# A change to a kernel

A Trainium2 kernel in Tile. Each change is traced through the code before it is run; then its result is given, and at the end why.

## The inputs

From the reference program:

~~~python
D_MODEL = 2048
BATCH = 1
SEQ = 256
DEPTH = 2
GRID_W = 64
CTX_LEN = 256
N_MIXERS = 3
EXPAND = 2
D_BRANCH = EXPAND * D_MODEL
FNET_GROUPS = 16
FNET_GROUP_DIM = D_BRANCH // FNET_GROUPS
ATTN_HEAD_DIM = 64
ATTN_Q_HEADS = D_BRANCH // ATTN_HEAD_DIM
ATTN_KV_HEADS = 8
ATTN_GROUP = ATTN_Q_HEADS // ATTN_KV_HEADS
WINDOW = 128
ATTN_BLOCK = 128
ROPE_BASE = 10000.0
GMLP_CHUNK = 128
GMLP_GROUPS = 16
GMLP_GROUP_DIM = D_BRANCH // GMLP_GROUPS
EPS = 1e-6
NEG_INF = -1e30
kernel_name = 'hybrid_fnet_swa_gmlp_prefix_dit'
_drawn_inputs = setup_inputs
def setup_inputs(seed: int = 0) -> dict:
    key = jax.random.key(seed)
    ks = jax.random.split(key, 18)
    n_of = [len(range(m, DEPTH, N_MIXERS)) for m in range(N_MIXERS)]
    kvw2 = 2 * ATTN_KV_HEADS * ATTN_HEAD_DIM
    def nrm(k, shape, s):
        return jax.random.normal(k, shape, jnp.float32) * s
    return {
        'x': nrm(ks[0], (BATCH, SEQ, D_MODEL), 1.0),
        'c': nrm(ks[1], (BATCH, D_MODEL), 1.0),
        'ctx': nrm(ks[2], (BATCH, CTX_LEN, D_MODEL), 1.0),
        'c_ctx': nrm(ks[3], (D_MODEL,), 1.0),
        'norm_g': 1.0 + nrm(ks[4], (DEPTH, D_MODEL), 0.02),
        'ada_w': nrm(ks[5], (DEPTH, D_MODEL, 3 * D_MODEL), 0.5 * D_MODEL ** -0.5),
        'ada_b': nrm(ks[6], (DEPTH, 3 * D_MODEL), 0.02),
        'w_out': nrm(ks[7], (DEPTH, D_BRANCH, D_MODEL), D_BRANCH ** -0.5),
        'fnet_w_in': nrm(ks[8], (n_of[0], D_MODEL, 2 * D_BRANCH), D_MODEL ** -0.5),
        'fnet_w_mix': nrm(ks[9], (n_of[0], FNET_GROUPS, FNET_GROUP_DIM, FNET_GROUP_DIM), FNET_GROUP_DIM ** -0.5),
        'attn_w_in': nrm(ks[10], (n_of[1], D_MODEL, 2 * D_BRANCH + kvw2), D_MODEL ** -0.5),
        'attn_sink': nrm(ks[11], (n_of[1], ATTN_Q_HEADS), 0.5),
        'gmlp_w_in': nrm(ks[12], (n_of[2], D_MODEL, 3 * D_BRANCH), D_MODEL ** -0.5),
        'gmlp_w_s': nrm(ks[13], (n_of[2], GMLP_GROUPS, GMLP_CHUNK, GMLP_CHUNK), GMLP_CHUNK ** -0.5),
        'gmlp_b_s': 1.0 + nrm(ks[14], (n_of[2], GMLP_GROUPS, GMLP_CHUNK), 0.02),
        'gmlp_ln_g': 1.0 + nrm(ks[15], (n_of[2], D_BRANCH), 0.02),
        'gmlp_ln_b': nrm(ks[16], (n_of[2], D_BRANCH), 0.02),
        'final_g': 1.0 + nrm(ks[17], (D_MODEL,), 0.02),
    }
def setup_inputs(seed=0):
    import zlib
    import numpy as np
    out = dict(_drawn_inputs(seed))
    spreads = {}
    factors = {'ctx': 4.084, 'norm_g': 8.0, 'ada_b': 4.499, 'attn_sink': 8.0, 'final_g': 2.823}
    for name, (base, spread) in spreads.items():
        noise = np.random.default_rng([zlib.crc32(name.encode()), seed]).standard_normal(out[name].shape)
        drawn = base * np.exp(spread * noise) if base else spread * noise
        out[name] = __import__('jax').numpy.asarray(drawn.astype(out[name].dtype))
    for name, factor in factors.items():
        out[name] = (out[name] * factor).astype(out[name].dtype)
    return out
~~~

## The kernel

This version passes the check below. Parts that the changes do not touch are left out, as marked.

~~~python
from contextlib import ExitStack, contextmanager, nullcontext
import numpy as np
import concourse.bass as bass
import concourse.tile as tile
from concourse import mybir
from concourse._compat import with_exitstack
from concourse.masks import make_identity
F32 = mybir.dt.float32
F32R = mybir.dt.float32r
F16 = mybir.dt.float16
AF = mybir.ActivationFunctionType
ALU = mybir.AluOpType
AX = mybir.AxisListType
P = 128
D = 2048
KT = D // P
DB = 4096
NB = DB // P
# ... lines 19 to 26 left out
def tile_dit(ctx: ExitStack, tc: tile.TileContext, a: dict, out: bass.AP):
# ... lines 28 to 30 left out
    rawp = ctx.enter_context(tc.tile_pool(name="raw", bufs=3))
    wsp = ctx.enter_context(tc.tile_pool(name="ws", bufs=6))
# ... lines 33 to 38 left out
    def raw(src, q=None):
        t = rawp.tile([P, D], F32, tag="raw", name="raw")
# ... lines 41 to 44 left out
    def act(dt=F32):
        return actp.tile([P, 512], dt, tag="act", name="act")
# ... lines 47 to 55 left out
        h = wsp.tile([P, 1024], F32R, tag="ws", name="wh")
        l = wsp.tile([P, 1024], F32R, tag="ws", name="wl")
# ... lines 58 to 76 left out
    def bits(dst, src, *ops):
        ops = [(c, op) for op, c in ops] + [(None, None)]
        kw = dict(op0=ops[0][1])
        if ops[1][1] is not None:
# ... lines 81 to 108 left out
    def split16(t, i, up):
        w = wsp.tile([P, 2, 1024], F16, tag="ws", name="wf")
# ... lines 111 to 120 left out
    def rsqrt(pool, src, w, tag, ahead=None, high=None):
# ... lines 122 to 124 left out
        if ahead is None:
# ... lines 126 to 132 left out
        if high is not None:
# ... lines 134 to 161 left out
        m = wsp.tile([P, 8, 127], F32, tag="ws", name="wm")
        fold_end[0] = V.tensor_tensor(m, v[:, :, 0, :], v[:, :, 1, :], op=ALU.subtract).ins
        if g < 2:
            t = wsp.tile([P, 8, 127], F32, tag="ws", name="wp")
# ... lines 166 to 194 left out
    with tc.tile_pool(name="st", reuse_waits="tile", bufs=1, side="right") as st:
# ... lines 196 to 214 left out
        ring = [["raw", -1] for _ in range(3)] + [["raw2", -1], ["raw2", 0]] + [["raw3", -1] for _ in range(2)]
        def raw_st(src, until, slots=7, kind=None):
            slot = min([r for r in ring[:slots] if kind in (None, r[0])], key=lambda r: r[1])
# ... lines 218 to 268 left out
                hl = [wsp.tile([P, 1024], F32R, tag="ws", name=n_) for n_ in ("xh", "xl")]
# ... lines 270 to 334 left out
        def fill_pe(n):
            for _ in range(n):
# ... lines 337 to 343 left out
        def opening_step(p):
# ... lines 345 to 351 left out
            us_ = units.get(p, ())
            fl = fills.get(p, (4, 4))
# ... lines 354 to 358 left out
            elif us_:
                for k in us_:
                    dft_unit(k, (0,))
            elif fl[0]:
# ... lines 363 to 380 left out
            elif p > 6 and fl[1]:
# ... lines 382 to 409 left out
            mt = wsp.tile([P, 2, GD], F32, tag="ws", name="mt")
# ... lines 411 to 436 left out
        wsr = wsp.tile([P, 512], F32, tag="ws", name="wsr")
# ... lines 438 to 450 left out
        spw = wsp.tile([P, 1024], F32R, tag="ws", name="spw")
# ... lines 452 to 485 left out
            l = wsp.tile([P, 8, 127], F32R, tag="ws", name=f"w{nm}l")
            h = wsp.tile([P, 8, 127], F32R, tag="ws", name=f"w{nm}h")
# ... lines 488 to 494 left out
            m = wsp.tile([P, 8, 127], F32, tag="ws", name="wm")
# ... lines 496 to 538 left out
    fd = [dram.tile([P, 512], F32, name=f"fd{b}") for b in range(NB)]
# ... lines 540 to 560 left out
    for g in range(G):
        for j in {13: (8, 9), 14: (10, 11)}.get(g, (g - 5,) if 5 <= g < 13 else ()):
# ... lines 563 to 583 left out
        elif g == 4:
# ... lines 585 to 591 left out
        elif g > 4:
# ... lines 593 to 608 left out
        elif g > 2:
# ... lines 610 to 631 left out
        elif 2 < g < G - 1:
            part(parts[:1])
        elif g == G - 1:
# ... lines 635 to 683 left out
    def ada_jobs():
# ... lines 685 to 703 left out
                                wf = wsp.tile([P, 1024], F32, tag="ws", name="wa")
# ... lines 705 to 710 left out
        while True:
# ... lines 712 to 726 left out
    def scan_loads1(n):
        for j in [next(scans1) for _ in range(n)]:
# ... lines 729 to 735 left out
    def scan_sums():
        while pend:
            t, c = pend.pop(0)
            S.activation(t, t, AF.Square, accum_out=c)
    def scan_loads(n):
        for j in [next(scans) for _ in range(n)]:
# ... lines 742 to 763 left out
    with tc.tile_pool(name="yp", reuse_waits="tile", bufs=32) as ypool:
        ys = []
        for b in range(NB):
            y = ypool.tile([P, 512], F32, tag="y", name="y")
            ys.append(y)
        hs = []
        hs_end = [None] * 3
        def make_hs(k):
            xt = act()
            hs_end[2] = nc.gpsimd.dma_start(xt, a["xT"][:, k, :]).ins
            hl = actp.tile([P, 1024], F16, tag="act", name="act")
# ... lines 775 to 784 left out
        def y_split0(i):
            for j in range(2):
                k = i % 16 * 2 + j
                if k < 28:
                    if i < 16:
                        t = (ypool if k > 1 else actp).tile([P, 1024], F16, tag="y" if k > 1 else "act", name="y")
# ... lines 791 to 796 left out
                last_cast[0] = S.activation(h, ys[k], AF.Copy, scale=up).ins
                last_sub[0] = V.scalar_tensor_tensor(l, ys[k], up, h if k < 28 else h.bitcast(F32), op0=ALU.mult, op1=ALU.subtract).ins
                yy[i, j] = (h, l)
        if True:
            def z_out(b, o, dn):
                y = ys[b]
# ... lines 803 to 807 left out
                if b >= 4:
                    with tc.issue_after(hs_end[0]) if b < 8 else nullcontext():
                        for _ in range(0 if b in (12, 20) else 1):
                            next(ada)
            zt, sc, sb = {}, {}, {4 + i: as_b(nrm[:, 38 + 2 * i : 40 + 2 * i]) for i in range(2)}
            def z_load(b):
                if b < NB:
# ... lines 815 to 817 left out
            o4 = [psum() for _ in range(4)]
# ... lines 819 to 835 left out
            for b in range(4):
                with tc.issue_after(last_dma[0]):
                    nc.sync.dma_start(ys[b], fd[b])
# ... lines 839 to 841 left out
            for b in range(4, NB):
                t, (up_, dn_) = zt.pop(b), sc.pop(b)
                w = [split16(t, i, up_) for i in range(2)]
                with tc.issue_after(last_cast[0]):
                    for i in [i for i in ysq if i < b - 1]:
                        S.activation(ysq.pop(i), ys[i], AF.Square, accum_out=scn[:, 80 + i : 81 + i])
                    scan_sums()
                z_load(b + 2)
                with tc.issue_after(last_dma[0]):
                    nc.sync.dma_start(ys[b], fd[b])
                o = psum()
                for k in range(KT):
                    if k == 1 and b + 1 < NB:
# ... lines 855 to 921 left out
        for i in range(32):
            sw, kg = i // 16, i % 16
            if kg == 0:
                o = [psum() for _ in range(8)]
# ... lines 926 to 929 left out
            if i < 14:
                scan_loads({6: 1, 7: 1, 8: 1, 9: 1}.get(i, 2))
            scan_loads1(w_rate.get(i, 0))
# ... lines 933 to 940 left out
            elif i == 31:
# ... lines 942 to 953 left out
            with tc.issue_after(last_sub[0]):
                for _ in range(ada_rate.get(i, 1)):
                    next(ada)
            edge = kg in (0, 15)
            for j, b in [(j, b) for b in range(8) for j in range(2)] if edge else [(j, b) for j in range(2) for b in range(8)]:
# ... lines 959 to 965 left out
                with tc.issue_after(st_end[0]) if last else nullcontext():
                    e = mm3(o[b], w[j][0][:, q], w[j][1][:, q], *yy[i, j], kg + j == 0, kg * 2 + j == NB - 1)
# ... lines 968 to 1001 left out
    r_ps = [psum()[:, 0:N] for _ in range(2)]
# ... lines 1003 to 1025 left out
    with tc.tile_pool(name="h1", reuse_waits="tile", bufs=12) as h1p:
        hz, zx = [], []
        v01, vs = [], []
        dsc = h1p.tile([P, 8], F32, name="dsc", bufs=1)
        ksc = h1p.tile([P, 7], F32, name="ksc", bufs=1)
        kx, ku, hdn = (ksc[:, c : c + 1] for c in (4, 5, 6))
        sqs1 = h1p.tile([P, 8, 2], F32, name="sqs1", bufs=1)
        ident16 = h1p.tile([P, P], F16, name="ident16", bufs=1)
        S.copy(ident16, ident)
        kT = []
        with tc.tile_pool(name="kvp", reuse_waits="tile", bufs=2) as kvp:
# ... lines 1037 to 1039 left out
            for k in range(KT):
                if k % 2 == 0:
                    zx.append(h1p.tile([P, 1024], F16, tag="h1", name="hzx"))
                z2 = zx[k // 2][:, k % 2 * 512 : k % 2 * 512 + 512], kvp.tile([P, 512], F16, tag="hz", name="hz", bufs=16)
# ... lines 1044 to 1069 left out
            def loads2(n):
                for j in [next(scans1) for _ in range(n)]:
# ... lines 1072 to 1074 left out
            o = [[psum() for _ in range(2)] for _ in range(4)]
# ... lines 1076 to 1131 left out
            dn = [actp.tile([P, 4, 2, 64], F32, tag="act", name="dn") for _ in range(2)]
            for i in range(2):
                V.tensor_scalar(dn[i].bitcast(I32), ex[:, i * N : (i + 1) * N].rearrange("p (h d) -> p h d", d=64).unsqueeze(2).broadcast_to([P, 4, 2, 64]), 23, None, op0=ALU.logical_shift_left)
            for tb in range(4):
                t = vs[tb][0]
                va = actp.tile([P, 8, P], F16, tag="act", name="v")
# ... lines 1138 to 1142 left out
        def layer1_f32(sl):
            xt = [sl.tile([P, D], F32, name=f"xt{tb}") for tb in range(2)]
            hT = sl.tile([P, KT, N], F32, name="hT")
            yT = sl.tile([P, NB, N], F32, name="yT")
# ... lines 1147 to 1156 left out
                n = rawp.tile([P, D], F32, tag="raw", name="raw")
# ... lines 1158 to 1164 left out
                pT = wsp.tile([P, 4, N], F32, tag="ws", name="pT")
# ... lines 1166 to 1171 left out
                    S.activation(p, o, AF.Exp, bias=m[:, 0:1], scale=-1.0, accum_out=m[:, 1:2])
                    S.activation(m[:, 2:3], m[:, 0:1], AF.Exp, bias=sink[:, h : h + 1])
                    V.scalar_tensor_tensor(m[:, 1:2], m[:, 1:2], 1.0 / PS, m[:, 2:3], op0=ALU.mult, op1=ALU.add)
                    V.reciprocal(m[:, 1:2], m[:, 1:2])
                    V.tensor_scalar(p, p, m[:, 1:2], 1.0 / PS, op0=ALU.mult, op1=ALU.mult)
                    o = psum()
                    for kb in range(4):
                        PE.transpose(o[:, kb * P : (kb + 1) * P], p[:, kb * P : (kb + 1) * P], ident)
                    S.copy(pT[:, :, tb * P : (tb + 1) * P], o.rearrange("p (k c) -> p k c", k=4))
                for kb in range(4):
                    PE.matmul(oo, v[:, kb], pT[:, kb], start=kb == 0, stop=kb == 3)
            for hk in range(8):
                oq = [psum() for _ in range(2)]
                for kg in range(4):
                    w = raw(a["wq"][hk, kg])
                    for k in range(kg * 4, kg * 4 + 4):
                        for tb in range(2):
                            PE.matmul(oq[tb], hT[:, k, tb * P : (tb + 1) * P], w[:, k % 4 * 512 : k % 4 * 512 + 512], start=k == 0, stop=k == KT - 1)
                qT = wsp.tile([P, 4, N], F32, tag="ws", name="qT")
                for tb in range(2):
                    qr = act()
                    roped(qr, oq[tb], tb, actp, "act", tab=tab)
                    o = psum()
                    for j in range(4):
                        PE.transpose(o[:, j * P : (j + 1) * P], qr[:, j * P : (j + 1) * P], ident)
                    S.copy(qT[:, :, tb * P : (tb + 1) * P], o.rearrange("p (j c) -> p j c", j=4))
                two = actp.tile([P, 4, 2, 64], F32, tag="act", name="two")
                for i in range(2):
                    V.tensor_copy(two[:, :, i], kv[0][:, :, hk * 64 : hk * 64 + 64])
                o = psum()
                for t in range(4):
                    PE.transpose(o[:, t * P : (t + 1) * P], two[:, t].rearrange("p i c -> p (i c)"), ident)
                kT = act()
                S.copy(kT, o)
                for j in range(4):
                    b = hk * 4 + j
                    oo, oz = psum()[:, 0:N], psum()[:, 0:N]
                    for hh in range(2):
                        r = slice(hh * 64, hh * 64 + 64)
                        head(2 * b + hh, r, qT[:, j], kT, kv[1][:, :, hk * 64 : hk * 64 + 64], oo[r])
                    w = raw(a["wz1"][b])
                    for k in range(KT):
                        PE.matmul(oz, w[:, k * P : (k + 1) * P], hT[:, k], start=k == 0, stop=k == KT - 1)
                    t = act()[:, 0:N]
                    S.activation(t, oz, AF.Tanh, scale=0.5)
                    V.scalar_tensor_tensor(t, t, 1.0, oz, op0=ALU.add, op1=ALU.mult)
                    V.scalar_tensor_tensor(yT[:, b], oo, 0.5, t, op0=ALU.mult, op1=ALU.mult)
            row = raw(gated.broadcast_to([P, D]))
            for nm, kn, c0, cn in (("wo1a", 4, 0, 1), ("wo1b", 2, 512, 2), ("wo1c", 4, 1536, 1)):
                o = [[psum() for _ in range(cn)] for _ in range(2)]
                for kg in range(NB // kn):
                    w = wsp.tile([P, 1024], F32, tag="ws", name="w"), wsp.tile([P, 1024], F32, tag="ws", name="w")
                    for i in range(2):
                        nc.sync.dma_start(w[i], a[nm][kg][:, i * 1024 : i * 1024 + 1024])
                    for k in range(kg * kn, kg * kn + kn):
                        for tb in range(2):
                            for c in range(cn):
                                q = (k % kn * cn + c) * 512
                                PE.matmul(o[tb][c], yT[:, k, tb * P : (tb + 1) * P], w[q // 1024][:, q % 1024 : q % 1024 + 512], start=k == 0, stop=k == NB - 1)
                for tb in range(2):
                    for c in range(cn):
                        q = slice(c0 + c * 512, c0 + c * 512 + 512)
                        t = act()
                        V.tensor_tensor(t, o[tb][c], row[:, q], op=ALU.mult)
                        V.tensor_tensor(xt[tb][:, q], xt[tb][:, q], t, op=ALU.add)
            row = raw(a["fg"].broadcast_to([P, D]))
            for tb in range(2):
                n = rawp.tile([P, D], F32, tag="raw", name="raw")
                S.activation(n, xt[tb], AF.Square, accum_out=s1[:, tb : tb + 1])
                V.scalar_tensor_tensor(xt[tb], xt[tb], rsqrt(sl, s1[:, tb : tb + 1], 1, f"t{tb}"), row, op0=ALU.mult, op1=ALU.mult)
                nc.sync.dma_start(out[tb * P : (tb + 1) * P], xt[tb])
        y1 = []
        raw1, fin = [None], []
        oA, kg1, yh = [], [0], []
        with tc.tile_pool(name="at", reuse_waits="tile", bufs=2) as at:
            kk, qq, obs, szs = {}, {}, {}, {}
# ... lines 1248 to 1258 stand in the diff
            uw, uy, ub, dn1 = (yq[:, c : c + 1] for c in (22, 23, 24, 25))
            def y_sums(n):
                while ynext[0] < n:
                    j = ynext[0]
                    ynext[0] += 1
                    S.activation(act(), y1[j], AF.Square, accum_out=yq[:, j : j + 1])
            def out_scale():
                o = psum()
                for c, i, st in ((0, 16, True), (0, 17, False), (1, 18, True)):
                    PE.matmul(o[:, c : c + 1], ones.broadcast_to([P, P]), yq[:, i : i + 1], start=st, stop=i > 16)
                V.tensor_scalar(yq[:, 28:30], o[:, 0:2], 2.0**-70, None, op0=ALU.max)
                V.tensor_scalar(yq[:, 20:22].bitcast(I32), yq[:, 28:30].bitcast(I32), 24, 23, op0=ALU.logical_shift_right, op1=ALU.logical_shift_left)
                V.tensor_scalar(yq[:, 22:24].bitcast(I32), yq[:, 20:22].bitcast(I32), -1.0, 204.0 * 2**23, op0=ALU.mult, op1=ALU.add)
                V.tensor_tensor(ub, uw, uy, op=ALU.mult)
                V.tensor_scalar(dn1.bitcast(I32), yq[:, 20:21].bitcast(I32), yq[:, 21:22].bitcast(I32), -27.0 * 2**23, op0=ALU.add, op1=ALU.add)
            yf = {}
            def y_half(j):
                t = (h1p if j < 8 else fin[0]).tile([P, 1024], F16, tag="h1" if j < 8 else "yf", name="yf", bufs=12 if j < 8 else 4)
                S.activation(t[:, 0:512], y1[j], AF.Copy, scale=uy)
                V.scalar_tensor_tensor(t[:, 512:1024], y1[j], uy, t[:, 0:512], op0=ALU.mult, op1=ALU.subtract)
                for i in range(2):
                    yf[j * 2 + i] = t[:, i * N : i * N + N], t[:, 512 + i * N : 512 + i * N + N]
            def y_parts(k):
                return yf[k] if k < 24 else (yh[k][:, 0:N], yh[k][:, N : 2 * N])
            def w_scaled(t, i):
                h, l = (wsp.tile([P, 1024], F32R, tag="ws", name=n_) for n_ in ("wh", "wl"))
                src = t[:, i * 1024 : (i + 1) * 1024]
                last_cast[0] = S.activation(h, src, AF.Copy, scale=ub).ins
# ... lines 1287 to 1293 stand in the diff
                return r
            turned = [None, None]
            def k_turn(hp):
                o = psum()
                for tb in range(4):
                    PE.transpose(o[:, tb * P : (tb + 1) * P], kr[tb][:, hp * P : (hp + 1) * P], ident)
                t = act()
                S.activation(t, o, AF.Copy, scale=ku)
                kT.append(t)
            def d_turn(half):
                o = psum()
                for j in range(4):
                    PE.transpose(o[:, j * P : (j + 1) * P], dn[half][:, j].rearrange("p c d -> p (c d)"), ident)
                V.tensor_scalar(dsc[:, half * 4 : half * 4 + 4], o[:, 0::P], dnk, dnk, op0=ALU.mult, op1=ALU.mult)
            def prep_kk(hk):
                kkh = at.tile([P, 512], F16, tag="kkh", name="kkh")
                kkl = at.tile([P, 512], F16, tag="kkl", name="kkl")
                b = (hk % 2) * 64
                src = kT[hk // 2][b : b + 64, :]
                for c in (0, 64):
                    S.copy(kkh[c : c + 64, :], src)
                for c in (0, 64):
                    (GP if hk else V).tensor_tensor(kkl[c : c + 64, :], src, kkh[b : b + 64, :], op=ALU.subtract)
                kk[hk] = (kkh, kkl)
            def q_squares(hk, oq):
                sq = at.tile([P, 2, 3], F32, tag="sq", name="sq")
                qt = at.tile([P, 8, 2, P], F16, tag="qt", name="qt")
                qq[hk] = qt, sq[:, :, 2]
                qw[hk] = oq, sq, [act(), act()]
                for tb in range(2):
                    S.activation(act(), oq[tb], AF.Square, scale=dnk, accum_out=sqs1[:, hk, tb : tb + 1])
            def q_scale(hk):
                x, up, sc = (qw[hk][1][:, :, c] for c in range(3))
                V.tensor_scalar(x, sqs1[:, hk], 2.0**-70, None, op0=ALU.max)
                V.tensor_scalar(x.bitcast(I32), x.bitcast(I32), 24, 23, op0=ALU.logical_shift_right, op1=ALU.logical_shift_left)
                V.tensor_scalar(up.bitcast(I32), x.bitcast(I32), -1.0, 204.0 * 2**23, op0=ALU.mult, op1=ALU.add)
                V.tensor_scalar(sc.bitcast(I32), x.bitcast(I32), kx.bitcast(I32), -30.0 * 2**23 - 2.0**31, op0=ALU.add, op1=ALU.add)
            def q_rope(hk, tb):
                roped(qw[hk][2][tb], qw[hk][0][tb], tb, actp, "act")
            def q_high(hk, tb):
                f = fqs[hk, tb] = actp.tile([P, 1024], F16, tag="act", name="fq")
                S.activation(f[:, 0:512], qw[hk][2][tb], AF.Copy, scale=qw[hk][1][:, tb, 1:2])
            def q_parts(hk, tb):
                qt, qr, up = qq[hk][0], qw[hk][2][tb], qw[hk][1][:, tb, 1:2]
                f = fqs.pop((hk, tb))
                V.scalar_tensor_tensor(f[:, 512:1024], qr, up, f[:, 0:512], op0=ALU.mult, op1=ALU.subtract)
                if hk:
                    nc.sync.dma_start_transpose(qt[:, :, tb, :], f)
                else:
                    pe_turn(qt, f, tb)
            def pe_turn(ft, f, tb):
                o = pp.tile([P, 8, P], F16, tag="ps", name="ps")
                for j in range(8):
                    pe_last[0] = PE.transpose(o[:, j, :], f[:, j * P : (j + 1) * P], ident16).ins
                return (S.copy if tb == 0 else V.tensor_copy)(ft[:, :, tb, :], o).ins
            pe_last, chain = [None], {}
            @contextmanager
            def in_order():
                traced = nc.cur_bb.bb.instructions
                n = len(traced)
                yield
                for i in traced[n:]:
                    if i.engine in (last_cast[0].engine, last_sub[0].engine, sp_engine):
# ... lines 1357 to 1375 stand in the diff
                    return at.tile([P, w], dt, tag="wx", name="wx", bufs=2)
                return wsp.tile([P, w], dt, tag="ws", name="wf")
            def cast(r):
                if r < len(srcs):
                    j = r % 4 if r < 8 else (r - 8) % 5
                    if j < 4:
                        parts = [(wtile(j, D, F16), wtile(j, D, F16), slice(0, D))]
                    else:
                        parts = [(actp.tile([P, 1024], F16, tag="act", name="wa"), actp.tile([P, 1024], F16, tag="act", name="wa"), slice(c, c + 1024)) for c in (0, 1024)]
                    for h, _, q in parts:
                        last_cast[0] = S.activation(h, rt[r][:, q], AF.Copy, scale=upk).ins
                    wt[r] = parts
            def sub_part(h, l, src):
                last_sub[0] = V.scalar_tensor_tensor(l, src, upk, h, op0=ALU.mult, op1=ALU.subtract).ins
            def sub(r, i=None):
                if r < len(srcs):
                    w = wt[r]
                    if i is None:
                        for h, l, q in w:
                            sub_part(h, l, rt[r][:, q])
                    else:
                        c = slice(i * 1024, i * 1024 + 1024)
                        h, l = w[i][0:2] if len(w) > 1 else (t[:, c] for t in w[0][0:2])
                        sub_part(h, l, rt[r][:, c])
                    if i != 0:
                        load(r + 3)
            def o_split(u):
                n = ulist[u][1]
                h, l = (wtile(n, 1024, F32R) for _ in range(2))
                split(h, l, rt[len(srcs) + n // 2][:, n % 2 * 1024 : n % 2 * 1024 + 1024])
                wt["o", n] = h, l
                if n % 2:
                    load(len(srcs) + n // 2 + 3)
            def emit_unit(p):
                if p >= len(ulist):
                    return
                kind, n, i = ulist[p]
                with tc.issue_after(pe_last[0]) if pe_last[0] else nullcontext():
                    if kind == "o":
                        if n == 0:
                            oA.extend([psum(), psum()])
                        h, l = wt.pop(("o", n))
                        for j in range(2):
                            pe_last[0] = o1_step(n * 2 + j, oA, *(t[:, j * 512 : (j + 1) * 512] for t in (h, l)))
                        return
                    w = wt[p // 2]
                    h, l = (t[:, 0:1024] if len(w) > 1 else t[:, p % 2 * 1024 : p % 2 * 1024 + 1024] for t in w[p % len(w)][0:2])
                    if kind == "q":
                        if i == 0:
                            oq_[n] = [psum(), psum()]
                        for j in range(2):
                            k = i * 2 + j
                            q = slice(j * 512, (j + 1) * 512)
                            for tb in range(2):
                                t = hz[k][0]
                                pe_last[0] = mm3(oq_[n][tb], t[:, tb * P : (tb + 1) * P], t[:, N + tb * P : N + (tb + 1) * P], h[:, q], l[:, q], k == 0, k == KT - 1)
                    else:
                        if (n % 2, i) == (0, 0):
                            oz_[n // 2] = psum()
                        o = oz_[n // 2][:, n % 2 * N : n % 2 * N + N]
                        for k in range(i * 8, i * 8 + 8):
                            q = slice((k % 8) * P, (k % 8 + 1) * P)
                            t = hz[k][0]
                            pe_last[0] = mm3(o, h[:, q], l[:, q], t[:, 0:N], t[:, N : 2 * N], k == 0, k == KT - 1)
            def gate(m):
                th = at.tile([P, 512], F32, tag="th", name="th", bufs=3)
                S.activation(th, oz_[m], AF.Tanh, scale=hdn)
                V.scalar_tensor_tensor(th, th, 1.0, oz_.pop(m), op0=ALU.add, op1=ALU.mult)
                szs[m] = th
            def emit_y(m):
                y1.append(act())
                V.scalar_tensor_tensor(y1[m], obs.pop(m), dsc[:, m // 2 : m // 2 + 1], szs.pop(m), op0=ALU.mult, op1=ALU.mult)
            def stage_s(b):
                hk, j = b // 4, b % 4
                kkh, kkl = kk[hk]
                qt, sc = qq[hk]
                pt = {}
                mx, sm, es = (at.tile([P, 2, 2], F32, tag=n_, name=n_) for n_ in ("mx", "sm", "es"))
                so = {}
                for tb in range(2):
                    for hh in range(2):
                        so[hh, tb] = psum()
                    for n, (jj, kx_) in enumerate(((j, kkh), (4 + j, kkh), (j, kkl))):
                        for hh in range(2):
                            r = slice(hh * 64, hh * 64 + 64)
                            pe_last[0] = PE.matmul(so[hh, tb], qt[r, jj, tb, :], kx_[r, :], start=n == 0, stop=n == 2).ins
                    for hh in range(2):
                        o = so[hh, tb]
                        V.tensor_tensor_reduce(o, o, mask[:, tb, :], sc[:, tb : tb + 1], nsink[:, 2 * b + hh : 2 * b + hh + 1], ALU.add, ALU.min, mx[:, hh, tb : tb + 1])
                for tb in range(2):
                    for hh in range(2):
                        pt[hh, tb] = at.tile([P, 512], F32, tag="p", name="p", bufs=4)
                        S.activation(pt[hh, tb], so[hh, tb], AF.Exp, bias=mx[:, hh, tb : tb + 1], scale=-1.0, accum_out=sm[:, hh, tb : tb + 1])
                for hh in range(2):
                    S.activation(es[:, hh], mx[:, hh], AF.Exp, bias=sink[:, 2 * b + hh : 2 * b + hh + 1])
                yield
                V.scalar_tensor_tensor(sm, sm, 1.0 / PS, es, op0=ALU.mult, op1=ALU.add)
                V.reciprocal(sm, sm)
                yield
                ft = [at.tile([P, 8, 2, P], F16, tag="ft", name="ft", bufs=4) for _ in range(2)]
                fs = {}
                for tb in range(2):
                    for hh in range(2):
                        if b < 31:
                            f = at.tile([P, 1024], F16, tag="f", name="f", bufs=4)
                        else:
                            f = actp.tile([P, 1024], F16, tag="act", name="f")
                            fs[hh, tb] = f
                        s1 = sm[:, hh, tb : tb + 1]
                        fa = S.activation(f[:, 0:512], pt[hh, tb], AF.Copy, scale=s1).ins
                        f_last[:] = fa, V.scalar_tensor_tensor(f[:, 512:1024], pt[hh, tb], s1, f[:, 0:512], op0=ALU.mult, op1=ALU.subtract).ins
                        if b < 31:
                            nc.sync.dma_start_transpose(ft[hh][:, :, tb, :], f)
                yield ft, fs
            def stage_o(blk, pair):
                hk = blk // 4
                if blk % 2 == 0:
                    obs[blk // 2] = psum()
                oo = obs[blk // 2][:, blk % 2 * N : blk % 2 * N + N]
                steps = [(kb, c, j) for kb in range(4) for c, j in ((0, kb), (64, kb), (0, 4 + kb))]
                for n, (kb, c, j) in enumerate(steps):
                    for hh, ft in enumerate(pair):
                        pe_last[0] = PE.matmul(oo[hh * 64 : hh * 64 + 64, :], v01[kb][:, hk, c : c + 64], ft[:, j, :, :].rearrange("p t q -> p (t q)"), start=n == 0, stop=n == len(steps) - 1).ins
            qw, fqs = {}, {}
            for r in range(3):
                load(r)
            for r in range(7):
                cast(r)
                sub(r)
                emit_unit(r * 2)
                if r == 1:
                    for hp in range(4):
                        k_turn(hp)
                if r == 2:
                    for half in range(2):
                        d_turn(half)
                    with tc.issue_after(last_cast[0]):
                        prep_kk(0)
                emit_unit(r * 2 + 1)
                if r == 3:
                    q_squares(0, oq_[0])
                    q_rope(0, 0)
                    q_scale(0)
                    q_rope(0, 1)
            for tb in range(2):
                q_high(0, tb)
                q_parts(0, tb)
# ... lines 1523 to 1535 stand in the diff
                            st_ = stage_s(b)
# ... lines 1537 to 1550 stand in the diff
                    elif p + 4 < len(ulist) :
                        o_split(p + 4)
                    if b < 32:
# ... lines 1554 to 1565 stand in the diff
                        cast(ahead[0])
# ... lines 1567 to 1580 stand in the diff
                    if b % 2 and 4 < b < 28:
                        y_sums(min((b - 3) // 2, 12))
                    for u in range(2, 4 if b < 32 else 1):
                        emit_unit(p + u)
                    if b == 29:
                        with tc.issue_after(pe_last[0]):
                            out_scale()
                    if b:
                        ft, fs = pts.pop(b - 1)
                        if fs:
                            with tc.issue_after(pe_last[0]):
                                for (hh, tb), f in fs.items():
                                    turned[tb] = pe_turn(ft[hh], f, tb)
                            emit_unit(p + 1)
                        with tc.issue_after(pe_last[0]):
                            stage_o(b - 1, ft)
                    if b == 32:
                        for u in range(p + 2, len(ulist)):
                            emit_unit(u)
# ... lines 1600 to 1606 stand in the diff
            nc.gpsimd.dma_start(gbc, gated.broadcast_to([P, D]))
            x2 = [[], []]
            def x2_load(c):
                for tb in range(2):
                    x2[tb].append(act())
                    nc.gpsimd.dma_start(x2[tb][c], x1d[tb, :, c * 512 : (c + 1) * 512])
            x2_load(0)
            fg = fp.tile([P, D], F32, name="fg")
            nc.gpsimd.dma_start(fg, a["fg"].broadcast_to([P, D]))
            ss = fp.tile([P, 9], F32, name="ss")
            sum_end = [None]
            def evac(tb, cb, o, c0=0, c1=512, col=None, square=True):
                col = tb * 4 + cb if col is None else col
                q, qx = slice(cb * 512 + c0, cb * 512 + c1), slice(c0, c1)
                t, x = act()[:, 0 : c1 - c0], x2[tb][cb][:, qx]
                V.tensor_tensor(t, o[:, qx], gbc[:, q], op=ALU.mult)
                sum_end[0] = V.tensor_tensor(x, x, t, op=ALU.add).ins
                if square:
                    S.activation(t, x, AF.Square, accum_out=ss[:, col : col + 1])
# ... lines 1626 to 1632 stand in the diff
                S.activation(gbc[:, 512:], gbc[:, 512:], AF.Copy, scale=dn1)
                for tb in range(2):
                    evac(tb, 0, oA[tb])
            smp = [act() for _ in range(2)]
            for d, w in zip(smp, (a["wq"].rearrange("h g p c -> p (h g) c"), a["wz1"].rearrange("n p c -> p n c"))):
                nc.gpsimd.dma_start(d.rearrange("p (n c) -> p n c", c=16), w[:, :, 0:16])
            def check():
                m = fp.tile([P, 64], F32, name="wm")
                c = fp.tile([P, 4], F32, name="ck")
                for i, d in enumerate(smp):
                    S.activation(d, d, AF.Square)
                    V.tensor_reduce(m[:, i * 32 : i * 32 + 32], d.rearrange("p (n c) -> p n c", c=16), axis=AX.X, op=ALU.add)
                for j in range(12, 16):
                    S.activation(act(), y1[j], AF.Square, accum_out=yq[:, j : j + 1])
                V.tensor_reduce(c[:, 0:1], yq[:, 0:16], axis=AX.X, op=ALU.add)
                V.tensor_reduce(c[:, 1:2], sqs1.rearrange("p h t -> p (h t)"), axis=AX.X, op=ALU.add)
                V.tensor_tensor(c[:, 0:1], c[:, 0:1], c[:, 1:2], op=ALU.add)
                V.tensor_scalar(c[:, 0:1], c[:, 0:1], 0.0, 0.0, op0=ALU.mult, op1=ALU.is_equal)
                o = psum()
                PE.matmul(o[:, 0:64], ones.broadcast_to([P, P]), m, start=True, stop=True)
                PE.matmul(o[:, 64:65], ones.broadcast_to([P, P]), c[:, 0:1], start=True, stop=True)
                V.tensor_reduce(c[:, 2:3], o[:, 0:64], axis=AX.X, op=ALU.min)
                V.tensor_scalar(c[:, 2:3], c[:, 2:3], upk, upk, op0=ALU.mult, op1=ALU.mult)
                V.tensor_scalar(c[:, 3:4], o[:, 64:65], float(P), None, op0=ALU.is_equal)
                V.scalar_tensor_tensor(fine, c[:, 2:3], 2048.0, c[:, 3:4], op0=ALU.is_ge, op1=ALU.mult)
            o = [[psum() for _ in range(2)] for _ in range(2)]
            for kg in range(16):
                if kg == 2:
                    first_rest()
                t = raw(a["wo1b"][kg])
                with tc.issue_after((turned if kg else f_last)[0]), tc.issue_after((turned if kg else f_last)[1]):
                    w = [split16(t, i, uw) if kg < 12 else w_scaled(t, i) for i in range(2)]
                if kg + 3 < 12:
                    with tc.issue_after(last_cast[0]), tc.issue_after(last_sub[0]):
                        y_half(kg + 3)
                if kg in (3, 5, 7):
                    x2_load(kg // 2)
                for j in range(2):
                    k = kg * 2 + j
                    wh, wl = w[j]
                    for tb in range(2):
                        for c in range(2):
                            q = slice(c * 512, (c + 1) * 512)
                            mm3(o[tb][c], *(t[:, tb * P : (tb + 1) * P] for t in y_parts(k)), wh[:, q], wl[:, q], k == 0, k == NB - 1)
            for tb in range(2):
                for c in range(2):
                    evac(tb, 1 + c, o[tb][c])
            o = [psum() for _ in range(2)]
            def step(k, tb, wh, wl, q=slice(0, 512), first=0, last=NB - 1):
                mm3(o[tb][:, q], *(t[:, tb * P : (tb + 1) * P] for t in y_parts(k)), wh[:, q], wl[:, q], k == first, k == last)
            def finish(tb):
                s2, v, t2, r = (fp.tile([P, 1], F32, tag=n_, name=n_, bufs=2) for n_ in ("s2", "fv", "ft", "fr"))
                n = 3 + tb
                with tc.issue_after(sum_end[0]):
                    V.tensor_reduce(s2, ss[:, tb * 4 : tb * 4 + n], axis=AX.X, op=ALU.add)
                V.tensor_scalar(s2, s2, D * EPS, None, op0=ALU.add)
                last = ss[:, tb * 4 + n : tb * 4 + n + 1]
                GP.tensor_tensor(v, last, s2, op=ALU.add)
                GP.tensor_tensor(r, v, mhalf[:, 0:1], op=ALU.pow)
                V.tensor_tensor(t2, r, r, op=ALU.mult)
                V.scalar_tensor_tensor(t2, t2, -0.5 * D**0.5, v, op0=ALU.mult, op1=ALU.mult)
                V.scalar_tensor_tensor(r, t2, 1.5 * D**0.5, r, op0=ALU.add, op1=ALU.mult)
                wide = rawp.tile([P, D], F32, tag="raw", name="wide")
                for c, c0, c1 in ((2, 0, 256), (0, 0, 512), (2, 256, 512), (3, 0, 512), (1, 0, 512)):
                    t = x2[tb][c][:, c0:c1]
                    q = slice(c * 512 + c0, c * 512 + c1)
                    if c == 3:
                        V.scalar_tensor_tensor(wide[:, q], t, r, fg[:, q], op0=ALU.mult, op1=ALU.mult)
                        q = slice(1280, D)
                        t = wide[:, q]
                    elif c == 2:
                        o_ = wide[:, q] if c0 else t
                        V.tensor_scalar(o_, t, r, None, op0=ALU.mult)
                        if c0:
                            continue
                    else:
                        S.activation(t, t, AF.Copy, scale=r)
                    (nc.scalar if tb and c == 1 else nc.sync).dma_start(out[tb * P : (tb + 1) * P, q], t)
            held = []
            for kg in range(8):
# ... lines 1713 to 1717 left out
                else:
                    w = []
                    for i in range(2):
                        if kg * 2 + i < 13:
                            for j in range(2):
# ... lines 1723 to 1730 left out
                                hl = actp.tile([P, 1024], F16, tag="act", name="wf")
# ... lines 1732 to 1746 left out
            for k, w in held[:-4]:
                step(k, 1, *w, last=NB - 5)
            evac(1, 3, o[1], square=False)
            for h in range(2):
                q = slice(h * 256, h * 256 + 256)
                o[1] = psum()
                for k, w in held[-4:]:
                    step(k, 1, *w, q, NB - 4)
# ... lines 1755 to 1793 left out
def _layout(i):
# ... lines 1795 to 1820 left out
    m["wz"] = ac(wf[:, DB + 512 :].reshape(KT, P, NB - 4, P).transpose(2, 1, 0, 3).reshape(NB - 4, P, D))
# ... lines 1822 to 1829 left out
    m["wz1"] = ac(wa[:, DB + 1024 :].reshape(KT, P, NB, P).transpose(2, 1, 0, 3).reshape(NB, P, D))
    w1 = i["w_out"][1]
    for nm, c0, kn, cn in (("wo1a", 0, 4, 512), ("wo1b", 512, 2, 1024), ("wo1c", 1536, 4, 512)):
        m[nm] = ac(w1[:, c0 : c0 + cn].reshape(NB // kn, kn, P, cn).transpose(0, 2, 1, 3).reshape(NB // kn, P, D))
# ... lines 1834 to 1837 left out
def kernel(**inputs):
# ... lines 1839 to 1843 left out
    aps = {k: nc.dram_tensor(f"in_{k}", v.shape, F32, kind="ExternalInput").ap() for k, v in arrays.items()}
    out = nc.dram_tensor("out_0", _OUT, F32, kind="ExternalOutput").ap()
# ... lines 1846 to 1849 left out
~~~

## The check

Each version is built for the chip and then run in the instruction-level simulator with its race detector on. The run must end, and the outputs must be finite and agree with the reference within bounds. A version can fail by a data race, a semaphore race, a deadlock, NaN or inf, wrong values, a read of memory that it has not written, or a refusal by the build. The simulator fills memory that was never written with NaN and refuses most reads of bytes that still belong to an earlier tile. Tile gives a tile its slot at its first write; tiles of one tag take their slots in the order in which the code first writes them, while other ready work may be reordered; a deadlock over slots is found when the kernel is built.

## Change 1, to the kernel above

~~~diff
--- before.py
+++ after.py
@@ -1248,11 +1248,11 @@
             def w1_next():
                 n = kg1[0]
                 kg1[0] += 1
-                if n % 2 == 0:
+                if n % 2 == 0 or raw1[0] is None:
                     raw1[0] = raw(a["wo1a"][n // 2])
                 return half_split(raw1[0], n % 2)
             def y_split(k):
-                t = act(F32R) if k < 8 else (h1p if k < 28 else fin[0]).tile([P, 512], F32R, tag="h1" if k < 28 else "ys", name="ys", bufs=12 if k < 28 else 4)
+                t = act(F32R) if k < 8 else (h1p if k < 30 else fin[0]).tile([P, 512], F32R, tag="h1" if k < 30 else "ys", name="ys", bufs=12 if k < 30 else 2)
                 split(t[:, 0:N], t[:, N : 2 * N], y1[k // 2][:, (k % 2) * N : (k % 2 + 1) * N], GP if k < 24 else V)
                 yh.append(t)
             ynext, f_last = [0], [None, None]
@@ -1287,7 +1287,7 @@
                 last_sub[0] = V.scalar_tensor_tensor(l, src, ub, h.bitcast(F32), op0=ALU.mult, op1=ALU.subtract).ins
                 return h, l
             def o1_step(k, os_, wh, wl):
-                while len(yh) <= min(k + 4, NB - 1) and (len(yh) < 28 or fin):
+                while len(yh) <= min(k + 4, NB - 1) and (len(yh) < 30 or fin):
                     y_split(len(yh))
                 for tb in range(2):
                     r = mm3(os_[tb], yh[k][:, tb * P : (tb + 1) * P], yh[k][:, N + tb * P : N + (tb + 1) * P], wh, wl, k == 0, k == NB - 1)
@@ -1357,19 +1357,19 @@
                         if i.engine in chain:
                             tc.add_manual_dep(i, chain[i.engine], mybir.DependencyInfo(mybir.DependencyClass.NoSync, mybir.DependencyReason.DATA), reason="issue_after")
                         chain[i.engine] = i.name
-            srcs = [("q", 0, i) for i in range(4)]
+            srcs = [("q", 0, i) for i in range(4)] + [("z", i, 0) for i in range(2)]
             for hk in range(8):
                 for j in range(2):
                     srcs += [("q", hk + 1, j * 2 + i) for i in range(2) if hk < 7]
-                    srcs += [("z", hk * 4 + j * 2 + i, 0) for i in range(2)]
+                    srcs += [("z", hk * 4 + j * 2 + i + 2, 0) for i in range(2) if hk * 2 + j < 15]
             zend = {(r * 2 + 1 - 14) // 4: n // 2 for r, (kind, n, _) in enumerate(srcs) if kind == "z" and n % 2}
-            ulist = [(kind, n, i * 2 + j) for kind, n, i in srcs for j in range(2)] + [("o", n, 0) for n in range(14)]
+            ulist = [(kind, n, i * 2 + j) for kind, n, i in srcs for j in range(2)] + [("o", n, 0) for n in range(15)]
             wq_, rt, wt, oq_, oz_ = {}, {}, {}, {}, {}
             def load(r):
                 if r < len(srcs):
                     kind, n, i = srcs[r]
                     rt[r] = raw(a["wq"][n, i] if kind == "q" else a["wz1"][n])
-                elif r < len(srcs) + 7:
+                elif r < len(srcs) + 8:
                     rt[r] = raw(a["wo1a"][r - len(srcs)])
             def wtile(j, w, dt):
                 if j % 4 == 3:
@@ -1523,13 +1523,14 @@
             for r in (7, 8):
                 cast(r)
                 sub(r)
+            gate(0)
             cast(9)
             pts, ahead = {}, [10]
             for b in range(33):
                 p = 14 + 4 * b
                 hk = b // 4
                 with in_order():
-                    if b % 4 == 2 and hk < 7:
+                    if b % 4 == 3 and hk < 7:
                         q_high(hk + 1, 1)
                     if b < 32:
                         with tc.issue_after(pe_last[0]):
@@ -1537,14 +1538,14 @@
                             next(st_)
                     if b % 2 and b > 2:
                         emit_y((b - 3) // 2)
-                    if b % 4 == 2 and hk < 7:
+                    if b % 4 == 3 and hk < 7:
                         q_parts(hk + 1, 0)
                         q_parts(hk + 1, 1)
                     if p + 4 < 128 and b % 2 == 0:
                         sub(ahead[0] - 1, 0)
                     if b < 32:
                         next(st_)
-                    while len(yh) < {27: 6, 28: 12, 29: 16, 30: 20, 31: 28}.get(b, 0):
+                    while len(yh) < {27: 8, 28: 14, 29: 18, 30: 24, 31: 30}.get(b, 0):
                         y_split(len(yh))
                     if p + 4 < 128:
                         sub(ahead[0] - 1, None if b % 2 else 1)
@@ -1554,12 +1555,12 @@
                         pts[b] = next(st_)
                     for u in range(2 if b < 32 else 1):
                         emit_unit(p + u)
-                    if b % 4 == 1 and hk < 7:
+                    if b % 4 == 2 and hk < 7:
                         q_squares(hk + 1, oq_[hk + 1])
                     if b in zend:
                         gate(zend[b])
                     if p + 4 < 128:
-                        for _ in range((1, 0, 1, 2)[b % 4]):
+                        for _ in range((2, 1, 0, 1)[b % 4]):
                             cast(ahead[0])
                             sub(ahead[0])
                             ahead[0] += 1
@@ -1567,14 +1568,14 @@
                         ahead[0] += 1
                     for u in range(max(p + 5, 128), min(p + 8, len(ulist))):
                         o_split(u)
-                    if b % 4 == 1 and hk < 7:
+                    if b % 4 == 2 and hk < 7:
                         q_rope(hk + 1, 0)
                         q_scale(hk + 1)
                         q_rope(hk + 1, 1)
                         q_high(hk + 1, 0)
                     if b % 4 == 1 and hk < 7:
                         prep_kk(hk + 1)
-                    while len(yh) < {29: 20, 30: 24}.get(b, 0):
+                    while len(yh) < {28: 16, 29: 22, 30: 28}.get(b, 0):
                         y_split(len(yh))
                     if b == 28:
                         V.tensor_reduce(yq[:, 18:19], yq[:, 0:12], axis=AX.X, op=ALU.add)
@@ -1600,7 +1601,7 @@
                         for j in range(3):
                             y_half(j)
                         emit_y(15)
-            kg1[0] = 14
+            kg1[0] = 15
         with tc.tile_pool(name="fin", reuse_waits="tile", bufs=1) as fp:
             fin.append(fp)
             gbc = fp.tile([P, D], F32, name="gbc")
@@ -1626,7 +1627,7 @@
                 if cb < 3:
                     GP.tensor_tensor(x, x, fg[:, q], op=ALU.mult)
             def first_rest():
-                for k in range(28, NB, 2):
+                for k in range(30, NB, 2):
                     w = w1_next()
                     for i in range(2):
                         o1_step(k + i, oA, *(t[:, i * 512 : (i + 1) * 512] for t in w))
~~~

### Trace

1. Hunks in order.
 - `w1_next`: also loads raw when `raw1[0] is None`.
 - `y_split`: tag "h1" up to k<30 (was 28); the fin tag "ys" drops from 4 bufs to 2.
 - `o1_step`: its bound 28 becomes 30.
 - `srcs`: z0 and z1 move to r=4,5. There are 15 "o" units (was 14), and `load` allows 8 wo1a raws.
 - `gate(0)` is added before `cast(9)`.
 - `q_high(hk + 1, 1)`/`q_parts` move to b%4==3; `q_squares`/`q_rope`/`q_high(hk + 1, 0)` move to b%4==2.
 - Cast rates become (2,1,0,1).
 - The two `yh` tables grow.
 - `kg1[0] = 15`; `first_rest` starts at 30.
 - Touched: tags raw, ws, wx, act, h1, th, ys, sq, qt and the PSUM tag.

2. Shape of `srcs`. 4 q + 2 z + 7·8 + 2 (hk=7 gives only z30, z31) = 64, so units 0..127 as before, and z covers 0..31 once. "o" units are 128..142.

3. Are gates placed after their units? z1 is r=5: (11-14)//4 = -1, never reached by b, so the explicit `gate(0)` serves it; units 8..11 run in the startup loop. z(4hk+3) is r=9+8hk: key 1+4hk, and p=18+16hk emits units 18,19+16hk before the gate. z(4hk+5) is r=13+8hk: key 3+4hk. z31 is r=63: key 28, p=126. Keys are distinct. Tag "th" has 3 bufs: at b=28 gates 13, 14, 15 are live and `emit_y(12)` ran at b=27. This holds.

4. Query timing. q(hk+1) has r=6,7,10,11+8hk, last unit 23+16hk. At b=2+4hk, p=22+16hk, so units 22,23 precede `q_squares`. `q_parts` at b=3+4hk precedes `stage_s(4hk+4)`. Data order holds.

5. Cast supply and slots. The diff's loop plus the printed `cast(ahead[0])` gives rate+1 per b: 3,2,1,2. b=0 casts 10, 11, 12; b=1 casts 13, 14; b=2 casts 15; b=3 casts 16, 17. From r=13 on, a cast(r) into ws or wx takes the tiles of r-5. At b=26, 63 is cast; at b=27 `sub(63, None)` completes it, before unit 126 at b=28.

6. PSUM at the tightest trip, b=4: oq_[2] 2, obs[1] 1, so 4, oz_[3] 1 = 8 banks. The size of the PSUM pool's ring stands in lines left out. At b=5 the new `so` banks reuse those the b=4 exps read. No shortage shows.

7. The "o" units. At b=31, p=138, `o_split(142)` writes o14 and unit 142 is emitted at b=32 by `range(1)`. It needs raw 71: `load(64 + 9//2 + 3)` at n=9 gives 71 < 72. Its ws pair comes from o10 (unit 138), whose operands were split at b=30 and b=29. yh[28], yh[29] come from y1[14], which `emit_y(14)` makes earlier at b=31. These close.

8. Does the faster `yh` table stall in the main loop? h1 has 12 slots: 8 hold the `hzx` tiles that units 126 and 127 read last, and yh 8..11 take the other 4. At b=28, yh[12], yh[13] wait for unit 126, traced later in the same b. Its operands were cast and subtracted by b=27, so PE can run it. At b=29, yh[20], yh[21] need k=8,9 (unit 132). ACT already waits for unit 132 in `o_split(136)`, whose ws pair was o4's, and unit 132 needs nothing later on ACT. At b=30, yh 24..27 need units 134,135, emitted just before; at b=31, yh 28,29 need unit 136. All of these are served.

9. Remainder of wo1a. `w1_next` with n=15 finds `raw1[0]` None, reloads `a["wo1a"][7]` and takes half 1: k=30,31. `first_rest` runs k=30 once, and `o1_step` makes yh[30], yh[31] in fin with 2 "ys" slots. Correct.

10. How long do the h1 tiles live afterwards? `y_parts` is `yf[k] if k < 24 else (yh[k][:, 0:N], ...)`, so yh[24..31] are read again as operands of the wo1b loop (kg=12..15) and by `step` for the last columns. Previously yh 24..27 lay in h1 and 28..31 in "ys". Now yh 24..29 lie in h1: six tiles.

11. `y_half(j)` takes `h1p` with tag "h1", bufs=12 for j<8, unchanged. Each such tile holds yf[2j], yf[2j+1], read at wo1b kg=j and again by `step(k, ...)` for wo1c. Permanent demand on h1: before, 4 + 8 = 12, exactly full. After, 6 + 8 = 14 against 12.

12. Run it. After unit 142 the 12 slots hold yh 18..29. `y_half(0..2)` at b=32 take the slots of yh 18..20. In the fin loop kg=0, 1, 2 trace `y_half(3)`, `(4)`, `(5)`, taking 21, 22, 23. Slots now hold yh 24..29 and six `yf` tiles. At kg=3, `y_half(6)` asks for a thirteenth.

13. Can any slot open before `y_half(6)` is needed? yf[12] is read at kg=6. yh[24] is not free before kg=12. The j=0 tile is not free before the wo1c steps of k=0, for both tb. Could those steps run early? Their weights come from raw and ws tiles that, by tag order, follow those of wo1b. wo1b kg=6 holds its `split16` pair in ws (6 slots) until its matmuls run, and those wait for yf[12]. Kg 7 needs yf[14] behind it, and kg 8 adds into the same PSUM tiles after kg 7; kg 9 and on queue for ws. So the kg=12 matmuls and wo1c weights cannot be reached. The wo1c loop is partly left out, but the kg=12..15 reads, the `y_half` line and the wo1c reads by `step` together leave no slot. The cycle is: `y_half(6)` waits for a slot; the slot waits for matmuls at kg≥12 or later; these wait for kg=6; kg=6 waits for `y_half(6)`.

14. Weighing. Schedule changes, gates and the wo1a count hold. The h1 over-subscription is certain on every schedule and should be found at build as a deadlock over slots; no wrong value would be seen first.

Verdict before the run: it deadlocks (chance of passing: 4 in 100).

### Result

The version deadlocked.

~~~text
DeadlockException: Deadlock detected!
Tile yf_17071 (needed by I-17072, InstActivation from kernel.py::1277) is waiting for a slot of tag 'h1' of pool 'h1' (bufs=12); all of that tag's slots are held by yf_16891, yf_16894, yf_16897, yf_16931, yf_16966, yf_17036, ys_16621, ys_16624, ys_16627, ys_16630, ys_16718, ys_16721.
Tile wf_17287 (needed by I-17288, InstActivation from kernel.py::112) is waiting for a slot of tag 'ws' of pool 'ws' (bufs=6); all of that tag's slots are held by wf_17178, wf_17181, wf_17213, wf_17216, wf_17252, wf_17255.
Tile raw_17381 (needed by I-17382, InstDMACopy from kernel.py::42) is waiting for a slot of tag 'raw' (without tag= or offset=, a tile's tag is its name) of pool 'raw' (bufs=3); all of that tag's slots are held by raw_17285, raw_17317, raw_17349.
If the tiles on a line above must be live at the same time, raise bufs= for their tag or give some of them another tag.
  line 1847, in kernel: with tile.TileContext(nc, schedule_with_timeline_sim=True) as tc:
~~~

## Trying a fix

Steps 11 to 13 found this: yf_17071 is `y_half(6)`, and the h1 holders are six yf and six ys tiles. A repair can cut h1's lasting demand from 14 to 12; the two slots given up by "ys" in fin have exactly the size of two yf tiles.

~~~diff
--- before.py
+++ after.py
@@ -1274,5 +1274,5 @@
             yf = {}
             def y_half(j):
-                t = (h1p if j < 8 else fin[0]).tile([P, 1024], F16, tag="h1" if j < 8 else "yf", name="yf", bufs=12 if j < 8 else 4)
+                t = (h1p if j < 6 else fin[0]).tile([P, 1024], F16, tag="h1" if j < 6 else "yf", name="yf", bufs=12 if j < 6 else 6)
                 S.activation(t[:, 0:512], y1[j], AF.Copy, scale=uy)
                 V.scalar_tensor_tensor(t[:, 512:1024], y1[j], uy, t[:, 0:512], op0=ALU.mult, op1=ALU.subtract)
~~~

h1 then keeps yh 24..29 and yf tiles 0..5: 6 + 6 = 12. The fin pool keeps 2 "ys" and 6 "yf" slots for j=6..11, the same eight slots of 2 KiB per partition as before the change. `y_half(6)` is traced at kg=3, when fin is open. What remains is a fault that the deadlock hid, such as a race around the fin tiles or wrong values from the left-out last columns; neither shows in the printed lines. Chance of passing: 85 in 100.

The patched version passed the check.

The pass confirms that 12 h1 slots suffice once `y_half` puts j=6 and j=7 in fin, and no hidden fault showed in the simulator; the patched version was not run on a chip. The patch cures the fault and keeps the order of work that the change set up. It gives back only the two fin slots that the change had saved: change 1 alone left fin six slots, two "ys" and four "yf", and the patch makes them eight again, two "ys" and six "yf". Another place is h1's `bufs=12`, raised to 14 in the `tile_pool` call, whose count `hzx` takes, and in the calls in `y_split` and `y_half`, if SBUF has room; that was not tried.

## Why change 1 failed

The deciding rule is slot arithmetic from the code: tiles of one tag, whatever their names, must fit together in its slots when none of them can be released until work that waits for the next tile has run. Before the change, yh 24..27 and the eight `y_half` tiles with `j < 8` made 4 + 8 = 12, exactly the `bufs=12` of h1, so the old boundary `k < 28` protected these lines with no slot to spare.

On a chip. The build stops while the instructions are being ordered, so no program exists and nothing reaches a chip.

The trace in hindsight. Steps 10 to 13 decided it, and their count and cycle hold. The holders in the message match step 12. Its `ws` and `raw` lines match step 13's account of kg 6 to 8 holding `split16` tiles and kg 9 queueing; the kg numbers are inferred from the spacing of the tile ids. Step 6 rested on a PSUM pool that stands in lines left out, and step 13 noted that the wo1c loop is partly unseen. The patched version keeps the gates, cast rates, `yh` tables and `kg1[0] = 15`, so its pass supports steps 3 to 9 taken together, with none of those hunks tested alone.

To carry over. When a change moves more tiles of one kind into a shared tag, list every tile that later code still reads, count all kinds that are live together against `bufs`, and follow the first request beyond that count to the read that would free a slot.
